# A change to a kernel

A Trainium2 kernel in Tile. Each change is traced through the code before it is run; then its result is given, and at the end why.

## The inputs

From the reference program:

~~~python
D_MODEL = 1024
BATCH = 1
SEQ = 2048
DEPTH = 1
PLE_DIM = 256
D_RG = D_MODEL // 2
RG_BLOCKS = 8
RG_BLOCK = D_RG // RG_BLOCKS
CONV_WIDTH = 4
RG_C = 8.0
D_HG = D_MODEL // 2
HG_HEAD_DIM = 128
HG_HEADS = D_HG // HG_HEAD_DIM
HG_CHUNK = 64
D_MIX = D_RG + D_HG
D_IN = 2 * D_RG + 4 * D_HG
EPS = 1e-6
kernel_name = "hymba_style_rglru_hgrn2_block"
_drawn_inputs = setup_inputs
def setup_inputs(seed: int = 0) -> dict:
    key = jax.random.key(seed)
    ks = jax.random.split(key, 20)
    f32 = jnp.float32
    nrm = lambda k, shape, scale: scale * jax.random.normal(k, shape, f32)
    u = jax.random.uniform(ks[10], (DEPTH, D_RG), f32, minval=0.9, maxval=0.999)
    s = u ** (1.0 / RG_C)
    rg_lambda = jnp.log(s) - jnp.log1p(-s)
    return {
        "x": jax.random.normal(ks[0], (BATCH, SEQ, D_MODEL), f32),
        "p": jax.random.normal(ks[1], (DEPTH, BATCH, SEQ, PLE_DIM), f32),
        "norm_mix_w": 1.0 + nrm(ks[2], (DEPTH, D_MODEL), 0.1),
        "w_in": nrm(ks[3], (DEPTH, D_MODEL, D_IN), D_MODEL ** -0.5),
        "conv_w": nrm(ks[4], (DEPTH, CONV_WIDTH, D_RG), CONV_WIDTH ** -0.5),
        "conv_b": nrm(ks[5], (DEPTH, D_RG), 0.01),
        "rg_wa": nrm(ks[6], (DEPTH, RG_BLOCKS, RG_BLOCK, RG_BLOCK), RG_BLOCK ** -0.5),
        "rg_ba": nrm(ks[7], (DEPTH, D_RG), 0.1),
        "rg_wx": nrm(ks[8], (DEPTH, RG_BLOCKS, RG_BLOCK, RG_BLOCK), RG_BLOCK ** -0.5),
        "rg_bx": nrm(ks[9], (DEPTH, D_RG), 0.1),
        "rg_lambda": rg_lambda,
        "hg_lb": nrm(ks[11], (DEPTH + 1, D_HG), 0.1),
        "hg_norm_w": 1.0 + nrm(ks[12], (DEPTH, HG_HEAD_DIM), 0.1),
        "w_out": nrm(ks[13], (DEPTH, D_MIX, D_MODEL), D_MIX ** -0.5),
        "ple_norm_w": 1.0 + nrm(ks[14], (DEPTH, D_MODEL), 0.1),
        "w_ple_gate": nrm(ks[15], (DEPTH, D_MODEL, D_MODEL), D_MODEL ** -0.5),
        "b_ple_gate": nrm(ks[16], (DEPTH, D_MODEL), 0.1),
        "w_ple_proj": nrm(ks[17], (DEPTH, PLE_DIM, D_MODEL), PLE_DIM ** -0.5),
        "final_norm_w": 1.0 + nrm(ks[18], (D_MODEL,), 0.1),
    }
def setup_inputs(seed=0):
    import zlib
    import numpy as np
    out = dict(_drawn_inputs(seed))
    spreads = {}
    factors = {'conv_b': 2.691,
     'rg_ba': 8.0,
     'rg_bx': 7.498,
     'hg_lb': 8.0,
     'ple_norm_w': 3.428,
     'b_ple_gate': 3.397}
    for name, (base, spread) in spreads.items():
        noise = np.random.default_rng([zlib.crc32(name.encode()), seed]).standard_normal(out[name].shape)
        drawn = base * np.exp(spread * noise) if base else spread * noise
        out[name] = __import__('jax').numpy.asarray(drawn.astype(out[name].dtype))
    for name, factor in factors.items():
        out[name] = (out[name] * factor).astype(out[name].dtype)
    return out
~~~

## The kernel

This version passes the check below.

~~~python
from contextlib import ExitStack
import concourse.bass as bass
import concourse.tile as tile
from concourse import mybir
from concourse._compat import with_exitstack
from concourse.masks import make_identity
F32 = mybir.dt.float32
F32R = mybir.dt.float32r
BF16 = mybir.dt.bfloat16
U32 = mybir.dt.uint32
AF = mybir.ActivationFunctionType
ALU = mybir.AluOpType
AX = mybir.AxisListType
UNITS = [("v", 0), ("v", 1), ("fq", 0), ("g", 0), ("a", 0), ("fq", 1), ("a", 1), ("fq", 2), ("a", 2), ("g", 1), ("a", 3),
         ("fq", 3)]
P = 128
T = 2048
D = 1024
KT = D // P
NB = 512
HT = 1024
NH = 4
EPS = 1e-6
PAD = 32
DOWN = 2.0 ** -64
V_CONVW, V_CONVB, V_BA, V_BX, V_LAM, V_LB0, V_LB1, V_HGN = 0, 16, 20, 24, 28, 32, 36, 40
NV = 41
@with_exitstack
def hymba_block(ctx: ExitStack, tc: tile.TileContext, x, xT, pT, w_in, vecs, rg_w, w_out, w_gate,
                w_ple, rows, out):
    nc = tc.nc
    PSUM = bass.MemoryType.PSUM
    const = ctx.enter_context(tc.tile_pool(name="const", bufs=1))
    ps = ctx.enter_context(tc.tile_pool(name="ps", bufs=1, space=PSUM))
    dram = ctx.enter_context(tc.tile_pool(name="dram", bufs=1, space=bass.MemoryType.DRAM))
    def pj(name):
        return ps.tile([P, NB], F32, tag="pj", name=name, bufs=3)
    def tp(name):
        return ps.tile([P, NB], F32, tag="tp", name=name, bufs=2)
    def gl(name):
        return ps.tile([P, NB], F32, tag="gl", name=name, bufs=3)
    lohi = (slice(0, 64), slice(64, P))
    y_dram = [[dram.tile([P, KT, NB], F32, name=f"y_dram{i}_{b}") for b in range(2)] for i in range(2)]
    p2 = ctx.enter_context(ExitStack())
    p1 = ctx.enter_context(ExitStack())
    p1r = ctx.enter_context(ExitStack())
    uT = p1.enter_context(tc.tile_pool(name="uT", bufs=1))
    wst = p1.enter_context(tc.tile_pool(name="wst", bufs=2))
    c1 = p1.enter_context(tc.tile_pool(name="c1", bufs=1))
    ap = p1.enter_context(tc.tile_pool(name="ap", bufs=1))
    bp = p1r.enter_context(tc.tile_pool(name="bp", bufs=1, side="right"))
    def bcast_row(i, name, pool):
        t = pool.tile([P, D], F32, name=name)
        nc.sync.dma_start(t, rows[i:i + 1, :].broadcast_to([P, D]))
        return t
    def split(hi, lo, src, lo_eng):
        nc.scalar.activation(hi, src, AF.Identity)
        lo_eng.tensor_tensor(lo, src, hi.bitcast(F32), ALU.subtract)
    def load_split(hi, lo, src, lo_eng, pool, tag, bufs, name):
        raw = pool.tile(list(hi.shape), F32, tag=tag, name=f"raw_{name}", bufs=bufs)
        nc.sync.dma_start(raw, src)
        split(hi, lo, raw, lo_eng)
    def mm3(acc, lh, ll, rh, rl, first, last):
        nc.tensor.matmul(acc, lhsT=lh, rhs=rh, start=first, stop=False)
        nc.tensor.matmul(acc, lhsT=lh, rhs=rl, start=False, stop=False)
        nc.tensor.matmul(acc, lhsT=ll, rhs=rh, start=False, stop=last)
    halo = c1.tile([P, NH, 3], F32, name="halo")
    nc.gpsimd.memset(halo, 0.0)
    h_last = c1.tile([P, NH], F32, name="h_last")
    nc.scalar.activation(h_last, halo[:, :, 0], AF.Identity)
    ident = const.tile([P, P], F32, name="ident")
    make_identity(nc, ident)
    neg_half = const.tile([P, 4], F32, name="neg_half")
    nc.gpsimd.memset(neg_half, -0.5)
    vec = const.tile([P, NV], F32, name="vec")
    nw = const.tile([P, KT], F32, name="nw")
    ones = const.tile([P, P], F32, name="ones")
    nc.gpsimd.memset(ones, 1.0)
    warm = tp("warm")
    for _ in range(12):
        nc.tensor.matmul(warm[:, 0:P], lhsT=ones, rhs=ones, start=True, stop=True)
    keep = bp.tile([P, NH, P], F32, name="keep")
    nc.gpsimd.memset(keep, 1.0)
    nc.gpsimd.affine_select(out=keep, in_=keep, pattern=[[0, NH], [1, P]], compare_op=ALU.is_ge, fill=0.0,
                            base=0, channel_multiplier=-1)
    sc_buf = [bp.tile([P, NH, P], F32, name=f"sc_buf{i}") for i in range(2)]
    d1 = bp.tile([P, NB], F32, name="d1")
    for t in sc_buf + [d1]:
        nc.gpsimd.memset(t, 0.0)
    up = bp.tile([P, 1], F32, name="up")
    nc.gpsimd.memset(up[0:64], 1.0 / DOWN)
    nc.gpsimd.memset(up[64:P], 1.0)
    state = [bp.tile([P, P], F32, name=f"state{j}") for j in range(NH)]
    e_last = bp.tile([P, NH], F32, name="e_last")
    sp8 = c1.tile([P, NH], F32, name="sp8")
    nsp8 = c1.tile([P, NH], F32, name="nsp8")
    lb = bp.tile([P, NH], F32, name="lb")
    omlb = bp.tile([P, NH], F32, name="omlb")
    def small_vectors():
        nc.sync.dma_start(vec, vecs[:, 0:NV])
        lam = vec[:, V_LAM:V_LAM + NH]
        c = [c1.tile([P, NH], F32, name=f"c{i}") for i in range(5)]
        nc.vector.tensor_scalar(c[0], lam, -1.0, 0.0, ALU.mult, ALU.max)
        nc.vector.tensor_scalar(c[1], lam, 0.0, None, ALU.min)
        nc.vector.tensor_tensor(c[1], c[1], c[0], ALU.subtract)
        nc.vector.scalar_tensor_tensor(c[1], lam, 0.0, c[0], ALU.max, ALU.add)
        nc.scalar.activation(c[2], c[1], AF.Exp, scale=-1.0)
        nc.vector.tensor_scalar(c[3], c[2], 2.0, None, ALU.add)
        nc.vector.reciprocal(c[3], c[3])
        nc.vector.tensor_tensor(c[2], c[2], c[3], ALU.mult)
        nc.vector.tensor_tensor(c[3], c[2], c[2], ALU.mult)
        nc.vector.tensor_scalar(c[4], c[3], 1.0 / 17, 1.0 / 15, ALU.mult, ALU.add)
        for n in (13, 11, 9, 7, 5, 3, 1):
            nc.vector.tensor_tensor(c[4], c[4], c[3], ALU.mult)
            nc.vector.tensor_scalar(c[4], c[4], 1.0 / n, None, ALU.add)
        nc.vector.tensor_tensor(c[4], c[4], c[2], ALU.mult)
        nc.vector.scalar_tensor_tensor(c[4], c[4], 2.0, c[0], ALU.mult, ALU.add)
        nc.vector.tensor_scalar(sp8, c[4], 8.0, None, ALU.mult)
        nc.vector.tensor_scalar(nsp8, c[4], -8.0, None, ALU.mult)
        l0, l1 = vec[:, V_LB0:V_LB0 + NH], vec[:, V_LB1:V_LB1 + NH]
        nc.vector.tensor_tensor(c[0], l0, l1, ALU.max)
        nc.vector.tensor_tensor(c[1], l0, c[0], ALU.subtract)
        nc.vector.tensor_tensor(c[2], l1, c[0], ALU.subtract)
        nc.scalar.activation(c[1], c[1], AF.Exp)
        nc.scalar.activation(c[2], c[2], AF.Exp)
        nc.vector.tensor_tensor(c[2], c[1], c[2], ALU.add)
        nc.vector.reciprocal(c[2], c[2])
        nc.vector.tensor_tensor(lb, c[1], c[2], ALU.mult)
        nc.vector.tensor_scalar(omlb, lb, -1.0, 1.0, ALU.mult, ALU.add)
    g_hi = c1.tile([P, 2 * NH, P], F32R, name="g_hi")
    g_lo = c1.tile([P, 2 * NH, P], F32R, name="g_lo")
    def load_gates():
        raw = ap.tile([P, 2 * NH, P], F32, tag="th", name="g_raw")
        for b in range(2):
            nc.sync.dma_start(raw[b * 64:(b + 1) * 64], rg_w)
        split(g_hi, g_lo, raw, nc.vector)
    def width(tag):
        return PAD if tag[0] in "pf" else 1
    def inv_rms(pool, ss, tag):
        ms = pool.tile([P, width(tag)], F32, tag="ms", name=f"ms_{tag}", bufs=2)[:, 0:1]
        if ss.shape[1] > 1:
            nc.vector.tensor_reduce(ms, ss, AX.X, ALU.add)
            ss = ms
        nc.vector.tensor_scalar(ms, ss, 1.0 / D, EPS, ALU.mult, ALU.add)
        rs = pool.tile([P, width(tag)], F32, tag="rs", name=f"rs_{tag}", bufs=2)[:, 0:1]
        nc.gpsimd.tensor_tensor(rs, ms, neg_half[:, 0:1], ALU.pow)
        return rs
    def rms_scale(pool, src, tag, junk):
        ss = pool.tile([P, width(tag)], F32, tag="ss", name=f"ss_{tag}", bufs=2)[:, 0:1]
        nc.scalar.activation(junk, src, AF.Square, accum_out=ss)
        return inv_rms(pool, ss, tag)
    def resident(src, n, pool, kt, name, raw_pool, raw_tags):
        his, los = [], []
        for k in range(kt):
            his.append(pool.tile([P, NB], F32R, tag=f"hi{k}_{n}", name=f"{name}_hi{k}_{n}"))
            los.append(pool.tile([P, NB], F32R, tag=f"lo{k}_{n}", name=f"{name}_lo{k}_{n}"))
            rp, tag, bufs = raw_tags[k] if isinstance(raw_tags[k], tuple) else (raw_pool, raw_tags[k], 1)
            load_split(his[k], los[k], src[k * P:(k + 1) * P, n * NB:(n + 1) * NB],
                       nc.vector if k % 2 else nc.gpsimd, rp, tag, bufs, f"{name}{k}_{n}")
        return his, los
    def transpose_blocks(dst, src):
        for i in range(4):
            for j in range(4):
                nc.vector.transpose(dst[32 * j:32 * j + 32, :, 32 * i:32 * i + 32],
                                    src[32 * i:32 * i + 32, :, 32 * j:32 * j + 32])
    orders = ((("v", 0), ("v", 1), ("a", 0), ("fq", 0), ("g", 0), ("a", 1), ("fq", 1), ("a", 2), ("fq", 2), ("a", 3),
               ("fq", 3), ("g", 1)),
              (("v", 0), ("v", 1), ("a", 0), ("fq", 0), ("g", 0), ("a", 1), ("fq", 1), ("a", 2), ("fq", 2), ("fq", 3),
               ("g", 1), ("a", 3)))
    later = []
    clock = [0]
    def after(n, fn):
        later.append((clock[0] + n, fn))
    def run_due(everything=False):
        for e in list(later):
            if everything or e[0] <= clock[0]:
                later.remove(e)
                e[1]()
    def tick():
        clock[0] += 1
        run_due()
    u_hi, u_lo = [[None, None] for _ in range(2)], [[None, None] for _ in range(2)]
    def load_xc(hf, tt):
        xc = ap.tile([P, KT, P], F32, tag=("xa", "xc", "ga", "i")[tt % 4], name=f"xcm_{hf}_{tt}")
        nc.sync.dma_start(xc, xT[hf * 8 + tt])
        return xc
    def x_rms(hf, tt, pool=None):
        nm = f"{hf}_{tt}"
        if pool:
            xt = bp.tile([P, D], F32, tag="gb", name=f"xt_{nm}", bufs=2)
        else:
            xt = ap.tile([P, D], F32, tag=("th", "r")[tt % 2], name=f"xt_{nm}")
        nc.sync.dma_start(xt, x[hf * HT + tt * P:hf * HT + (tt + 1) * P, :])
        return rms_scale(pool or ap, xt, nm, ap.tile([P, D], BF16, tag="xh", name=f"junk_{nm}", bufs=2))
    def prep_u(hf, tt, rs=None):
        b, c0 = tt // 4, (tt % 4) * P
        if u_hi[hf][b] is None:
            u_hi[hf][b] = uT.tile([P, KT, NB], F32R, tag=f"uh{b}", name=f"uh_{hf}_{b}")
            u_lo[hf][b] = uT.tile([P, KT, NB], F32R, tag=f"ul{b}", name=f"ul_{hf}_{b}")
        nm = f"{hf}_{tt}"
        rs = rs or x_rms(hf, tt)
        xc = load_xc(hf, tt)
        dg = ap.tile([P, P], F32, tag="xl", name=f"dg_{nm}", bufs=2)
        nc.vector.tensor_scalar(dg, ident, rs, None, ALU.mult)
        pr = (gl if hf and tt >= 4 else tp)(f"rs_{nm}")[:, 0:P]
        nc.tensor.matmul(pr, lhsT=ones, rhs=dg, start=True, stop=True)
        step = 4 if hf == 0 else KT
        for k0 in range(0, KT, step):
            ks = slice(k0, k0 + step)
            for k in range(k0, k0 + step):
                nc.vector.scalar_tensor_tensor(xc[:, k], xc[:, k], nw[:, k:k + 1], pr, ALU.mult, ALU.mult)
            split(u_hi[hf][b][:, ks, c0:c0 + P], u_lo[hf][b][:, ks, c0:c0 + P], xc[:, ks], nc.vector)
    wv = []
    def load_w(hf, n, between=None, raw_pool=None, *raw_tags):
        hi = wst.tile([P, KT, 256], F32R, tag="whi", name=f"whi_{hf}_{n}", bufs=2)
        lo = wst.tile([P, KT, 256], F32R, tag="wlo", name=f"wlo_{hf}_{n}", bufs=2)
        for q in range(4):
            s = slice(2 * q, 2 * q + 2)
            load_split(hi[:, s], lo[:, s], w_in[n][:, s], nc.vector if raw_pool and q % 2 else nc.gpsimd,
                       raw_pool or wst, *(raw_tags[q // 2] if raw_pool else ("wraw", 2)), f"w_{hf}_{n}_{q}")
            if between:
                between(q)
        return hi, lo
    start = []
    def begin():
        nc.sync.dma_start(nw, vecs[:, NV:NV + KT])
        def part(tt):
            xc = load_xc(0, tt)
            uh, ul = (bp.tile([P, KT, P], F32R, name=f"u{g}_first{tt}") for g in ("h", "l"))
            start.append([uh, ul])
            for k0 in range(0, KT, 2):
                ks = slice(k0, k0 + 2)
                for k in range(k0, k0 + 2):
                    nc.vector.tensor_scalar(xc[:, k], xc[:, k], nw[:, k:k + 1], None, ALU.mult)
                split(uh[:, ks], ul[:, ks], xc[:, ks], nc.vector)
        part(0)
        def between(q):
            if q == 1:
                part(1)
        wv.append(load_w(0, 0, between, bp, ("on", 4), ("on", 4)))
        wv.append(load_w(0, 1, None, bp, ("kn", 2), ("q", 2)))
        for tt in range(4):
            if tt < 2:
                prep_u(0, 2 + tt)
            else:
                start[tt - 2].append(x_rms(0, tt - 2, bp))
    def half(hf):
        def project(w, half, b, name):
            acc = pj(name)
            cs = slice(half * P, (half + 1) * P)
            for k in range(KT):
                mm3(acc, w[0][:, k, cs], w[1][:, k, cs], u_hi[hf][b][:, k, :], u_lo[hf][b][:, k, :], k == 0, k == KT - 1)
            return acc
        def silu_into(dst, acc):
            nc.scalar.activation(dst, acc, AF.Sigmoid)
            nc.vector.tensor_tensor(dst, acc, dst, ALU.mult)
        v_pair = [None, None]
        gate_b = [None] * NH
        waiting = []
        def v_tiles(w, pair, t2):
            if t2 == 0:
                v_pair[pair] = bp.tile([P, HT // P, 256], F32, tag="v", name=f"v_{hf}_{pair}", bufs=2)
            acc = pj(f"v_{hf}_{pair}_{t2}")
            unscaled = hf == 0 and t2 == 0
            for i in range(2):
                b, c0 = t2 // 2, (2 * (t2 % 2) + i) * P
                if unscaled:
                    uh, ul = start[i][:2]
                else:
                    uh, ul = (u[hf][b][:, :, c0:c0 + P] for u in (u_hi, u_lo))
                o = acc[:, i * 256:(i + 1) * 256]
                for k in range(KT):
                    mm3(o, uh[:, k], ul[:, k], w[0][:, k, :], w[1][:, k, :], k == 0, k == KT - 1)
            dst = v_pair[pair][:, 2 * t2:2 * t2 + 2, :]
            if unscaled:
                for i in range(2):
                    nc.scalar.activation(dst[:, i], acc[:, i * 256:(i + 1) * 256], AF.Identity, scale=start[i][2])
            else:
                nc.scalar.activation(dst, acc.rearrange("p (a c) -> p a c", a=2), AF.Identity)
            tick()
        def unit_g(w, pair):
            gt = [bp.tile([P, HT], F32, tag="gb", name=f"gb_{hf}_{2 * pair + i}", bufs=2) for i in range(2)]
            for b in range(2):
                for i in range(2):
                    acc = project(w, i, b, f"g_{hf}_{pair}_{i}_{b}")
                    silu_into(gt[i][:, b * NB:(b + 1) * NB], acc)
                    if b == 1:
                        gate_b[2 * pair + i] = gt[i]
                    tick()
        def unit_a(w, j):
            nm = f"{hf}_{j}"
            xa = ap.tile([P, HT + 3], F32, tag="xa", name=f"xa_{nm}")
            xc = ap.tile([P, HT], F32, tag="xc", name=f"xc_{nm}")
            ga = ap.tile([P, HT], F32, tag="ga", name=f"ga_{nm}")
            r = ap.tile([P, HT], F32, tag="r", name=f"r_{nm}")
            i_ = ap.tile([P, HT], F32, tag="i", name=f"i_{nm}")
            is_ = ap.tile([P, HT], F32, tag="th", name=f"is_{nm}")
            nc.vector.tensor_copy(xa[:, 0:3], halo[:, j, :])
            def gates(b, xp):
                s = slice(b * NB, (b + 1) * NB)
                for c in range(2):
                    pg = gl(f"rg_{nm}_{b}_{c}")
                    nc.tensor.matmul(pg, lhsT=g_hi[:, 2 * j + c, :], rhs=xp[c], start=True, stop=False)
                    nc.tensor.matmul(pg, lhsT=g_lo[:, 2 * j + c, :], rhs=xp[c], start=False, stop=True)
                    for dst, vb, h in ((r, V_BA, lohi[c]), (is_, V_BX, lohi[1 - c])):
                        nc.scalar.activation(dst[h, s], pg[h], AF.Sigmoid, bias=vec[h, vb + j:vb + j + 1])
                if b == 1:
                    recur()
            def recur():
                nc.vector.tensor_copy(halo[:, j, :], xa[:, HT:HT + 3])
                for c in range(2):
                    nc.vector.tensor_copy(i_[lohi[c]], is_[lohi[1 - c]])
                th = ap.tile([P, HT], F32, tag="th", name=f"th_{nm}")
                nc.vector.tensor_tensor(i_, i_, xc, ALU.mult)
                nc.scalar.activation(th, r, AF.Tanh, scale=sp8[:, j:j + 1])
                nc.scalar.activation(r, r, AF.Exp, scale=nsp8[:, j:j + 1])
                nc.scalar.activation(xc, r, AF.Square)
                nc.vector.scalar_tensor_tensor(th, xc, 1.0, th, ALU.add, ALU.mult)
                nc.scalar.activation(th, th, AF.Sqrt)
                if hf == 0:
                    nc.vector.memset(th[:, 0:1], 1.0)
                nc.vector.tensor_tensor(i_, i_, th, ALU.mult)
                nc.vector.tensor_tensor_scan(r, r, i_, h_last[:, j:j + 1], ALU.mult, ALU.add)
                nc.vector.tensor_copy(h_last[:, j:j + 1], r[:, HT - 1:HT])
                nc.vector.tensor_tensor(ga, ga, r, ALU.mult)
                for b in range(2):
                    nc.sync.dma_start(y_dram[hf][b][:, j, :], ga[:, b * NB:(b + 1) * NB])
            for b in range(2):
                s = slice(b * NB, (b + 1) * NB)
                acc = project(w, 0, b, f"xa_{nm}_{b}")
                nc.scalar.activation(xa[:, 3 + b * NB:3 + (b + 1) * NB], acc, AF.Identity)
                cw = vec[:, V_CONVW + 4 * j:V_CONVW + 4 * j + 4]
                nc.vector.tensor_scalar(xc[:, s], xa[:, b * NB:b * NB + NB], cw[:, 0:1],
                                        vec[:, V_CONVB + j:V_CONVB + j + 1], ALU.mult, ALU.add)
                for q in range(1, 4):
                    nc.vector.scalar_tensor_tensor(xc[:, s], xa[:, b * NB + q:b * NB + q + NB], cw[:, q:q + 1],
                                                   xc[:, s], ALU.mult, ALU.add)
                xp = [ap.tile([P, NB], F32R, tag=("xh", "xl")[c], name=f"xp{c}_{nm}_{b}", bufs=2) for c in range(2)]
                for c in range(2):
                    m, o = lohi[c], lohi[1 - c]
                    nc.scalar.activation(xp[c][m], xc[m, s], AF.Identity)
                    nc.vector.tensor_tensor(xp[c][o], xc[m, s], xp[c][m].bitcast(F32), ALU.subtract)
                after(3, lambda b=b, xp=xp: gates(b, xp))
                tick()
                acc = project(w, 1, b, f"ga_{nm}_{b}")
                silu_into(ga[:, s], acc)
                tick()
        def unit_b(w, j, b):
            nm = f"{hf}_{j}_{b}"
            first = hf == 0 and b == 0
            acc = project(w, 0, b, f"f_{nm}")
            f = bp.tile([P, NB], F32, tag="f", name=f"f_{nm}", bufs=1)
            kn = bp.tile([P, NB], F32, tag="kn", name=f"kn_{nm}", bufs=2)
            nc.scalar.activation(f, acc, AF.Sigmoid)
            nc.scalar.activation(kn, acc, AF.Sigmoid, scale=-1.0)
            nc.vector.tensor_scalar(f, f, omlb[:, j:j + 1], lb[:, j:j + 1], ALU.mult, ALU.add)
            nc.vector.tensor_copy(d1[:, 0::64], f[:, 0::64])
            nc.vector.memset(f[:, 0::64], 0.0)
            cp = bp.tile([P, NB], F32, tag="cp", name=f"cp_{nm}", bufs=1)
            nc.vector.tensor_tensor_scan(cp, f, d1, 0.0, ALU.mult, ALU.add)
            rc = bp.tile([P, NB], F32, tag="rc", name=f"rc_{nm}", bufs=1)
            nc.vector.reciprocal(rc, cp)
            cv = cp.rearrange("p (n h c) -> p n h c", n=4, h=2)
            rv = rc.rearrange("p (n h c) -> p n h c", n=4, h=2)
            mid = bp.tile([P, 4, 1], F32, tag="mid", name=f"mid_{nm}", bufs=2)
            rmid = bp.tile([P, 4, 1], F32, tag="rmid", name=f"rmid_{nm}", bufs=2)
            nc.vector.tensor_copy(mid, cv[:, :, 0, 63:64])
            nc.vector.tensor_scalar(rmid, rv[:, :, 0, 63:64], DOWN, None, ALU.mult)
            dec = bp.tile([P, 4, 1], F32, tag="dec", name=f"dec_{nm}", bufs=2)
            if not first:
                nc.vector.tensor_tensor(dec[:, 0], e_last[:, j:j + 1], mid[:, 0], ALU.mult)
            nc.vector.tensor_tensor(dec[:, 1:4], cv[:, 0:3, 1, 63:64], mid[:, 1:4], ALU.mult)
            nc.vector.tensor_copy(e_last[:, j:j + 1], cv[:, 3, 1, 63:64])
            nc.vector.tensor_tensor(cv[:, :, 0, :], cv[:, :, 0, :], rmid.broadcast_to([P, 4, 64]), ALU.mult)
            nc.vector.tensor_tensor(rv[:, :, 0, :], rv[:, :, 0, :], mid.broadcast_to([P, 4, 64]), ALU.mult)
            nc.vector.scalar_tensor_tensor(kn, kn, omlb[:, j:j + 1], rc, ALU.mult, ALU.mult)
            tick()
            acc = project(w, 1, b, f"q_{nm}")
            q = bp.tile([P, NB], F32, tag="q", name=f"q_{nm}", bufs=2)
            nc.scalar.activation(q, acc, AF.Sigmoid)
            nc.vector.scalar_tensor_tensor(q, acc, P ** -0.5, q, ALU.mult, ALU.mult)
            nc.vector.tensor_tensor(q, q, cp, ALU.mult)
            vt = v_pair[j // 2]
            hc = slice((j % 2) * P, (j % 2) * P + P)
            cs = [slice(n * P, (n + 1) * P) for n in range(4)]
            def scores():
                psc = gl(f"sc_{nm}")
                for c in cs:
                    nc.tensor.matmul(psc[:, c], lhsT=kn[:, c], rhs=q[:, c], start=True, stop=True)
                sc = sc_buf[(2 * j + b) % 2]
                nc.vector.copy_predicated(sc, keep.bitcast(U32), psc.rearrange("p (n t) -> p n t", n=4))
                pk = tp(f"kT_{nm}")
                for c in cs:
                    nc.tensor.transpose(pk[:, c], kn[:, c], ident)
                kT = bp.tile([P, NB], F32, tag="kT", name=f"kT_{nm}", bufs=2)
                nc.scalar.activation(kT, pk, AF.Identity)
                after(1, lambda: states(sc, kT))
            def states(sc, kT):
                pds = gl(f"ds_{nm}")
                for n, c in enumerate(cs):
                    nc.tensor.matmul(pds[:, c], lhsT=kT[:, c], rhs=vt[:, 4 * b + n, hc], start=True, stop=True)
                sps = []
                for n, c in enumerate(cs):
                    if first and n == 0:
                        nc.vector.tensor_copy(state[j], pds[:, c])
                        sps.append(None)
                    else:
                        sp = bp.tile([P, P], F32, tag="sp", name=f"sp_{nm}_{n}", bufs=4)
                        nc.scalar.activation(sp, state[j], AF.Identity, scale=dec[:, n])
                        nc.vector.tensor_tensor(state[j], pds[:, c], sp, ALU.add)
                        sps.append(sp)
                after(1 if hf and j == 3 else 2, lambda: outputs(sc, sps))
            def outputs(sc, sps):
                po = gl(f"o_{nm}")
                for n, c in enumerate(cs):
                    nc.tensor.matmul(po[:, c], lhsT=sc[:, n, :], rhs=vt[:, 4 * b + n, hc], start=True,
                                     stop=sps[n] is None)
                    if sps[n] is not None:
                        nc.tensor.matmul(po[:, c], lhsT=q[:, c], rhs=sps[n], start=False, stop=True)
                pv = po.rearrange("p (n v) -> p n v", n=4)
                on = bp.tile([P, 4, P], F32, tag="on", name=f"on_{nm}", bufs=4)
                nc.scalar.activation(on, pv, AF.Square, scale=up)
                ms = bp.tile([P, 4], F32, tag="ms", name=f"ms_{nm}", bufs=2)
                nc.vector.tensor_reduce(ms, on, AX.X, ALU.add)
                nc.vector.tensor_scalar(ms, ms, 1.0 / P, EPS, ALU.mult, ALU.add)
                rs = bp.tile([P, 4, 1], F32, tag="rsb", name=f"rs_{nm}", bufs=2)
                nc.gpsimd.tensor_tensor(rs[:, :, 0], ms, neg_half, ALU.pow)
                nc.vector.tensor_scalar(rs, rs, up, None, ALU.mult)
                nc.vector.tensor_tensor(on, pv, rs.broadcast_to([P, 4, P]), ALU.mult)
                after(1, lambda: finish(on))
            def finish(on):
                if gate_b[j] is None:
                    after(1, lambda: finish(on))
                    return
                pt = tp(f"oT_{nm}")
                for n, c in enumerate(cs):
                    nc.tensor.transpose(pt[:, c], on[:, n, :], ident)
                yb = bp.tile([P, NB], F32, tag="yb", name=f"yb_{nm}", bufs=1)
                nc.vector.scalar_tensor_tensor(yb, pt, vec[:, V_HGN:V_HGN + 1], gate_b[j][:, b * NB:(b + 1) * NB],
                                               ALU.mult, ALU.mult)
                nc.sync.dma_start(y_dram[hf][b][:, NH + j, :], yb)
            after(3 if b else 2, scores)
            tick()
        for n, (kind, j) in enumerate(orders[hf]):
            if kind == "v" and j == 0:
                if hf == 0:
                    begin()
                    tiles = ((), (4, 5), (6, 7), (0, 1))
                else:
                    wv[:] = [load_w(1, 0), load_w(1, 1)]
                    tiles = ((4, 5), (6, 7), (), ())
                for t2 in range(4):
                    for tt in tiles[t2]:
                        prep_u(hf, tt, *(start[tt][2:] if hf == 0 and tt < 2 else ()))
                    for pair in range(2):
                        v_tiles(wv[pair], pair, t2)
                if hf == 0:
                    small_vectors()
                    load_gates()
            elif kind == "fq":
                w = load_w(hf, UNITS.index((kind, j)))
                for b in range(2):
                    unit_b(w, j, b)
            elif kind == "g":
                if hf == 0 and j == 1:
                    for n in range(2):
                        after(2 + n, lambda n=n: (prep_u(1, 2 * n), prep_u(1, 2 * n + 1)))
                unit_g(load_w(hf, UNITS.index((kind, j))), j)
            elif kind == "a":
                if hf == 1 and j == 3:
                    after(1, load_wo)
                unit_a(load_w(hf, UNITS.index((kind, j))), j)
    wo, wpl, wg, wop, first, pw_bc = [], [], [], [], [], []
    def load_y(tt, pool, bufs, raw_pool, raw_tag):
        ts = slice(tt * P, (tt + 1) * P)
        yh = pool.tile([P, KT, P], F32R, tag="yh", name=f"yh_{tt}", bufs=bufs)
        yl = pool.tile([P, KT, P], F32R, tag="yl", name=f"yl_{tt}", bufs=bufs)
        src = y_dram[tt // 8][tt // 4 % 2][:, :, (tt % 4) * P:(tt % 4 + 1) * P]
        for g in range(2):
            gs = slice(4 * g, 4 * g + 4)
            load_split(yh[:, gs], yl[:, gs], src[:, gs], nc.gpsimd, raw_pool, raw_tag, 2, f"y_{tt}_{g}")
        if tt % 4 == 0:
            h = wop[0].tile([P, D], F32, tag="h", name=f"h_{tt}")
        else:
            h = pool.tile([P, D], F32, tag="h", name=f"h_{tt}", bufs=3)
        nc.sync.dma_start(h, x[ts, :])
        return yh, yl, h
    def load_wo():
        p1r.close()
        wop.append(p2.enter_context(tc.tile_pool(name="wop", bufs=1, side="right", reuse_waits="tile")))
        for n in range(2):
            his, los = [], []
            for g in range(2):
                raw = wst.tile([P, 4, NB], F32, tag=("whi", "wlo")[g], name=f"wo_raw{n}_{g}", bufs=2)
                nc.sync.dma_start(raw, w_out[g * NB:(g + 1) * NB, n * NB:(n + 1) * NB].rearrange(
                    "(k p) c -> p k c", p=P))
                for k in range(4):
                    his.append(wop[0].tile([P, NB], F32R, name=f"wo_hi{n}_{g}_{k}"))
                    end = 24 if n == 1 and g == 1 and k == 3 else 0
                    los.append(wop[0].tile([P, NB + end], F32R, name=f"wo_lo{n}_{g}_{k}")[:, 0:NB])
                    split(his[-1], los[-1], raw[:, k], nc.vector if k % 2 else nc.gpsimd)
            wo.append((his, los))
            if n == 0:
                first.extend(load_y(0, wop[0], 1, wst, "wraw"))
                pw_bc.append(bcast_row(1, "pw_bc", wop[0]))
    half(0)
    half(1)
    run_due(True)
    p1.close()
    tmp = p2.enter_context(tc.tile_pool(name="tmp", bufs=1, reuse_waits="tile"))
    wplp, wgp0, wgp1 = (p2.enter_context(tc.tile_pool(name=n, bufs=1, reuse_waits="tile"))
                        for n in ("wplp", "wgp0", "wgp1"))
    def out_proj(tt, n, yh, yl, h):
        ns = slice(n * NB, (n + 1) * NB)
        acc = pj(f"o2_{tt}_{n}")
        for k in range(KT):
            mm3(acc, yh[:, k, :], yl[:, k, :], wo[n][0][k], wo[n][1][k], k == 0, k == KT - 1)
        nc.vector.tensor_tensor(h[:, ns], acc, h[:, ns], ALU.add)
    def normed(tt, h):
        u2 = tmp.tile([P, D], F32, tag="u2", name=f"u2_{tt}")
        rs = rms_scale(tmp, h, f"p_{tt}", u2)
        nc.vector.scalar_tensor_tensor(u2, h, rs, pw_bc[0], ALU.mult, ALU.mult)
        u2T = wop[0].tile([P, KT, P], F32, tag=("yh", "yl")[tt % 2], name=f"u2T_{tt}")
        transpose_blocks(u2T, u2.rearrange("t (k d) -> t k d", k=KT))
        return u2T
    def gate(tt, uh, ul, h):
        ts = slice(tt * P, (tt + 1) * P)
        ph = tmp.tile([P, 2, P], F32R, tag="ph", name=f"ph_{tt}")
        pl = tmp.tile([P, 2, P], F32R, tag="pl", name=f"pl_{tt}")
        load_split(ph, pl, pT[:, ts].rearrange("(k p) t -> p k t", p=P), nc.gpsimd, tmp, "raw", 2, f"p_{tt}")
        pps = []
        for n in range(2):
            pp = gl(f"pp_{tt}_{n}")
            for k in range(2):
                mm3(pp, ph[:, k, :], pl[:, k, :], wpl[n][0][k], wpl[n][1][k], k == 0, k == 1)
            pps.append(pp)
        pieces = ((0, NB), (NB, NB + 256), (NB + 256, D)) if tt == NT - 1 else ((0, NB), (NB, D))
        ss = tmp.tile([P, PAD], F32, tag="ss3", name=f"ss3_{tt}", bufs=2)
        for i, (c0, c1) in enumerate(pieces):
            n, ns = c0 // NB, slice(c0, c1)
            cs = slice(c0 - n * NB, c1 - n * NB)
            acc = pj(f"g2_{tt}_{i}")[:, cs]
            for k in range(KT):
                mm3(acc, uh[:, k, :], ul[:, k, :], wg[n][0][k][:, cs], wg[n][1][k][:, cs], k == 0, k == KT - 1)
            gt = tmp.tile([P, NB], F32, tag="gt", name=f"gt_{tt}_{i}", bufs=2)[:, cs]
            nc.vector.tensor_tensor(gt, acc, gb_bc[:, ns], ALU.add)
            nc.scalar.activation(gt, gt, AF.Sigmoid)
            nc.vector.tensor_tensor(gt, pps[n][:, cs], gt, ALU.mult)
            nc.vector.tensor_tensor(h[:, ns], h[:, ns], gt, ALU.add)
            nc.scalar.activation(gt, h[:, ns], AF.Square, accum_out=ss[:, i:i + 1])
        rs = inv_rms(tmp, ss[:, 0:len(pieces)], f"f_{tt}")
        if tt < NT - 1:
            nc.vector.scalar_tensor_tensor(h, h, rs, fw_bc, ALU.mult, ALU.mult)
            nc.sync.dma_start(out[ts, :], h)
        else:
            nc.vector.scalar_tensor_tensor(h[:, 0:NB], h[:, 0:NB], rs, fw_bc[:, 0:NB], ALU.mult, ALU.mult)
            nc.sync.dma_start(out[ts, 0:NB], h[:, 0:NB])
            nc.vector.scalar_tensor_tensor(h[:, NB:D], h[:, NB:D], rs, fw_bc[:, NB:D], ALU.mult, ALU.mult)
            nc.sync.dma_start(out[ts, NB:D], h[:, NB:D])
    def split_u2(tt, last):
        tags = ("yh", "yl") if last else ("uh", "ul")
        uh, ul = (tmp.tile([P, KT, P], F32R, tag=g, name=f"u2{g}_{tt}", bufs=2 if last else 1) for g in tags)
        for g in range(2):
            gs = slice(4 * g, 4 * g + 4)
            split(uh[:, gs], ul[:, gs], u2T[tt][:, gs], nc.vector)
        return uh, ul
    NT = T // P
    ys, hs, u2T, parts = {0: first}, {}, {}, {}
    for tt in range(NT + 2):
        if tt < NT:
            yh, yl, hs[tt] = ys.pop(tt) if tt in ys else load_y(tt, tmp, 2, tmp, "raw")
            if tt == 0:
                ys[1] = load_y(1, tmp, 2, tmp, "raw")
                wpl = [resident(w_ple, n, wplp, 2, "wpl", wgp0, [f"{p}{4 - n}_0" for p in ("lo", "hi")])
                       for n in range(2)]
                wg = [resident(w_gate, n, p, KT, "wg", p, [f"{q}_{n}" for q in ("lo7", "hi7", "lo6", "hi6", "lo5")]
                               + 3 * [(tmp, "gt", 2)]) for n, p in enumerate((wgp0, wgp1))]
                gb_bc = bcast_row(2, "gb_bc", wgp1)
                fw_bc = bcast_row(3, "fw_bc", wgp1)
            for n in range(2):
                out_proj(tt, n, yh, yl, hs[tt])
            u2T[tt] = normed(tt, hs[tt])
            if tt == NT - 1:
                parts[tt - 1] = split_u2(tt - 1, True)
        elif tt == NT:
            parts[tt - 1] = split_u2(tt - 1, True)
        if tt >= 2:
            gate(tt - 2, *parts[tt - 2], hs[tt - 2])
        if 1 <= tt < NT - 1:
            parts[tt - 1] = split_u2(tt - 1, False)
def _layout(inp):
    import numpy as np
    g = {k: np.asarray(v) for k, v in inp.items()}
    col = lambda v: np.ascontiguousarray(v.reshape(-1, P).T)
    swap = lambda v: np.roll(v, 64, axis=0)
    gates = (g["rg_wa"][0], g["rg_wx"][0])
    rg_w = np.stack([np.concatenate([gates[n % 2][n], gates[1 - n % 2][n]], axis=1) for n in range(8)], axis=1)
    w = g["w_in"][0].reshape(KT, P, 3072)
    xa, ga, q, f, v, gg = (i * 512 for i in range(6))
    cols = {"v": lambda j: (v + 2 * j * P, v + (2 * j + 1) * P), "g": lambda j: (gg + 2 * j * P, gg + (2 * j + 1) * P),
            "fq": lambda j: (f + j * P, q + j * P), "a": lambda j: (xa + j * P, ga + j * P)}
    blocks = [cols[kind](j) for kind, j in UNITS]
    w_in = np.stack([np.concatenate([w[:, :, a:a + P], w[:, :, b:b + P]], axis=2).transpose(1, 0, 2)
                     for a, b in blocks])
    conv = g["conv_w"][0].reshape(4, NH, P).transpose(2, 1, 0).reshape(P, 16)
    vecs = np.concatenate([conv, col(g["conv_b"][0]), col(g["rg_ba"][0]), swap(col(g["rg_bx"][0])),
                           col(g["rg_lambda"][0]), col(g["hg_lb"][0]), col(g["hg_lb"][1]),
                           col(g["hg_norm_w"][0]), col(g["norm_mix_w"][0])], axis=1)
    rows = np.stack([g["norm_mix_w"][0], g["ple_norm_w"][0], g["b_ple_gate"][0], g["final_norm_w"]])
    return {
        "x": g["x"][0], "xT": g["x"][0].reshape(T // P, P, KT, P).transpose(0, 3, 2, 1), "pT": g["p"][0, 0].T, "w_in": w_in, "vecs": vecs, "rg_w": rg_w,
        "w_out": g["w_out"][0], "w_gate": g["w_ple_gate"][0], "w_ple": g["w_ple_proj"][0],
        "rows": rows,
    }
def kernel(**inputs):
    import numpy as np
    import concourse.bacc as bacc
    from concourse.bass_utils import run_bass_kernel_spmd as run
    nc = bacc.Bacc("TRN2", target_bir_lowering=False, num_devices=1, dynamic_dma_scratch_size=1024)
    arrays, args = {}, []
    for name, a in _layout(inputs).items():
        a = np.ascontiguousarray(a)
        arrays[f"in_{name}"] = a
        args.append(nc.dram_tensor(f"in_{name}", a.shape, mybir.dt.from_np(a.dtype), kind="ExternalInput").ap())
    args.append(nc.dram_tensor("out_0", (T, D), F32, kind="ExternalOutput").ap())
    with tile.TileContext(nc, schedule_with_timeline_sim=True) as tc:
        hymba_block(tc, *args)
    r = run(nc, [arrays], core_ids=[0])
    return r.results[0]["out_0"].reshape(1, T, D)
~~~

## The check

Each version is built for the chip and then run in the instruction-level simulator with its race detector on. The run must end, and the outputs must be finite and agree with the reference within bounds. A version can fail by a data race, a semaphore race, a deadlock, NaN or inf, wrong values, a read of memory that it has not written, or a refusal by the build. The simulator fills memory that was never written with NaN and refuses most reads of bytes that still belong to an earlier tile. Tile gives a tile its slot at its first write; tiles of one tag take their slots in the order in which the code first writes them, while other ready work may be reordered; a deadlock over slots is found when the kernel is built. The race detector takes semaphore waits and drains, with what follows from them, as order. Queue order serves between TensorE's matmuls and transposes, except in the row-tile case below; on another engine it does not order a compute instruction's write after an earlier compute instruction's read, whatever the distance. It also counts as data races, when nothing orders them, two engines on one PSUM bank and 32-partition quadrant, reads included; two matmuls from different row tiles of one tiling mode into one bank and quadrant; and two Pool instructions in which different Q7 cores both read or both write the same 16 partitions, the cores being counted from each operand's start partition. A wait on an engine's compute instruction covers its earlier compute instructions. Most reads of SBUF or PSUM bytes last written under another tensor's name are refused, padding included.

## Change 1, to the kernel above

~~~diff
--- before.py
+++ after.py
@@ -439,7 +439,7 @@
                 nc.vector.scalar_tensor_tensor(yb, pt, vec[:, V_HGN:V_HGN + 1], gate_b[j][:, b * NB:(b + 1) * NB],
                                                ALU.mult, ALU.mult)
                 nc.sync.dma_start(y_dram[hf][b][:, NH + j, :], yb)
-            after(3 if b else 2, scores)
+            after((3 if hf and j == 3 else 4) if b else 2, scores)
             tick()
         for n, (kind, j) in enumerate(orders[hf]):
             if kind == "v" and j == 0:
~~~

### Trace

1. The diff has one hunk, the last `after(...)` of `unit_b`. For b=1, `scores` is now due 4 ticks later instead of 3, except for hf=1, j=3, which keeps 3. For b=0 it stays 2. Code order changes for users of `kn` (2 slots), `q` (2), `sp` (4), `on` (4), the PSUM tags `gl` (3) and `tp` (2), `v` (2), and the persistent `sc_buf[(2*j+b)%2]`, which is `sc_buf[b]`. No shape or operand changes.

2. Clock of one fq unit starting at c: ticks reach c+1..c+4. `scores(j,0)` is appended at clock c+1 and runs at c+3, `states` at c+4, `outputs` at c+6. `scores(j,1)` is appended at clock c+3. It ran at c+6, with states at c+7 and outputs at c+9; it now runs at c+7, with states at c+8 and outputs at c+10.

3. Half 0: the fq units are 12 or 8 ticks apart, as g and a units take 4 each. With 8 between them the next `scores(.,1)` comes at c+15, after `outputs` at c+10. The next b=1 `q` is written between c+11 and c+12, also later. Nothing inverts on `sc_buf[1]` here.

4. Half boundary: fq3 starts at c, g1 ends at c+8, `v_tiles` pair 0 ticks c+9, and pair 1 writes its new `v` tile before tick c+10. `outputs(3,1)` now comes at c+10 and reads the old pair 1. Can that block? The writer waits for a slot while the reader is later in code. The reader needs `gl`, `sc`, `sp` and `q`, none of which depends on the new `v` tile, so ready work can overtake. This place closes.

5. Half 1: `("fq", 2), ("fq", 3)` are adjacent. Let fq2 start at c and fq3 at c+4. `scores(2,1)` takes 4 ticks: appended at c+3, due c+7. `scores(3,1)` keeps 3: appended at clock c+7, due c+10. `scores(3,0)` is due c+7.

6. Is `kn` a cycle? `kn(3,1)` is first written between c+6 and c+7, and `scores(2,1)` now reads `kn(2,1)` at c+7. That reader needs `q(2,1)`, `kn(2,1)`, `gl` and `tp`, none fed by `kn(3,1)`. It can be scheduled first, so no cycle arises here.

7. `states(2,1)` runs at c+8 and appends `outputs(2,1)` for c+10. `states(3,0)`, also at c+8, appends `outputs(3,0)` for c+9 by `1 if hf and j == 3`. At tick c+10, `for e in list(later)` goes in append order: `scores(3,1)` was appended at clock c+7, before `outputs(2,1)` at c+8. So `scores(3,1)` is traced first. Formerly `outputs(2,1)` stood at c+9, ahead of it.

8. Both use `sc_buf[1]`: (2*2+1)%2 = 1 and (2*3+1)%2 = 1. The trace now has `nc.vector.copy_predicated(sc, ...)` of head 3 before `lhsT=sc[:, n, :]` in head 2's outputs. It is one persistent tile, so head 2 depends on head 3's copy and would use head 3's scores. Taken alone, that is wrong values.

9. Can the schedule get that far? `scores(3,1)` reads `q(3,1)`, whose first write needs one of two `q` slots. Those are held by `q(2,1)`, read by `outputs(2,1)`, and `q(3,0)`, read by `outputs(3,0)`. If any freed slot may be taken, `outputs(3,0)` could free one.

10. `outputs(3,0)` needs `sp(3,0)_0..3`. The tag `sp` has `bufs=4`, and the code writes the four `sp(2,1)` tiles first at c+8, then those of (3,0). Every slot is therefore held by `sp(2,1)_n` until the matmul `rhs=sps[n]` of `outputs(2,1)`. That matmul follows the `start=True` matmul into the same `po` columns, which reads `sc_buf[1]`.

11. The chain closes: `sp(3,0)` waits for `outputs(2,1)`; that waits for the `copy_predicated` of `scores(3,1)`; that needs `psc` from `q(3,1)`; `q(3,1)` waits for `q(2,1)`, released by `outputs(2,1)`, or `q(3,0)`, released by `outputs(3,0)`, which waits for `sp(3,0)`. In addition `gl` tiles are first written in code order, so `po(2,1)` follows `psc(3,1)`. Reordering ready work cannot break this.

12. Remaining places: `on` has 4 slots and `finish` only moves by a tick; `load_wo` comes at the last a unit, after fq3 and g1. Neither adds an earlier fault.

13. Ranking: the slot cycle is certain and is found at the build, before any value could be computed. The wrong scores of step 8 would only appear if the cycle did not exist. The forecast is a deadlock.

Verdict before the run: it deadlocks (chance of passing: 3 in 100).

### Result

The version deadlocked.

~~~text
DeadlockException: Deadlock detected!
Tile q_1_3_1_5307 (needed by I-5308, InstActivation from kernel.py::380) is waiting for a slot of tag 'q' of pool 'bp' (bufs=2); all of that tag's slots are held by q_1_2_1_5076, q_1_3_0_5187.
Tile sp_1_3_0_0_5333 (needed by I-5334, InstActivation from kernel.py::409) is waiting for a slot of tag 'sp' of pool 'bp' (bufs=4); all of that tag's slots are held by sp_1_2_1_0_5316, sp_1_2_1_1_5319, sp_1_2_1_2_5322, sp_1_2_1_3_5325.
Tile raw_wg7_0_5962 (needed by I-5963, InstDMACopy from kernel.py::61) is waiting for a slot of tag 'gt' of pool 'tmp' (bufs=2); all of that tag's slots are held by raw_wg5_0_5950, raw_wg6_0_5956.
Tile h_5_6743 (needed by I-6744, InstDMACopy from kernel.py::486) is waiting for a slot of tag 'h' of pool 'tmp' (bufs=3); all of that tag's slots are held by h_1_5892, h_2_6188, h_3_6373.
Tile yh_3_6363 (needed by I-6367, InstActivation from kernel.py::57) is waiting for a slot of tag 'yh' of pool 'tmp' (bufs=2); all of that tag's slots are held by yh_1_5882, yh_2_6178.
Tile raw_p_1_6454 (needed by I-6455, InstDMACopy from kernel.py::61) is waiting for a slot of tag 'raw' of pool 'tmp' (bufs=2); all of that tag's slots are held by raw_y_3_0_6365, raw_y_3_1_6369.
If the tiles on a line above must be live at the same time, raise bufs= for their tag or give some of them another tag.
  line 626, in kernel: with tile.TileContext(nc, schedule_with_timeline_sim=True) as tc:
~~~

## Trying a fix

Step 11 found it: `q_1_3_1_5307` waits behind `q_1_2_1_5076` and `q_1_3_0_5187`, and `sp_1_3_0_0_5333` behind the four `sp_1_2_1_*` tiles. With `sc_buf[1]` shared by the two heads as it is, a repair must trace `outputs(2,1)` of half 1 before `scores(3,1)`; only head 2's fourth tick there breaks that.

~~~diff
--- before.py
+++ after.py
@@ -440,5 +440,5 @@
                                                ALU.mult, ALU.mult)
                 nc.sync.dma_start(y_dram[hf][b][:, NH + j, :], yb)
-            after((3 if hf and j == 3 else 4) if b else 2, scores)
+            after((3 if hf and j >= 2 else 4) if b else 2, scores)
             tick()
         for n, (kind, j) in enumerate(orders[hf]):
~~~

With 3 ticks for head 2 in half 1, `scores(2,1)` comes at c+6 and `outputs(2,1)` at c+9, ahead of `scores(3,1)` at c+10, so the `q` and `sp` slots free as before. The units of half 0 and heads 0 and 1 of half 1 keep the longer delay and have eight or more ticks before the next fq unit. The new reader of old `v` at the half boundary remains, but the deadlock message lists no tile of it. No slot count changes; a fault hidden until simulation is the small risk. Chance of passing: 91 in 100.

The patched version passed the check.

The run confirms that the slot cycle is gone and that delay 4 holds for half 0 and for heads 0 and 1 of half 1, the half boundary included; the patched version was not run on a chip. The patch cures the fault by restoring the trace order. It gives up the extra tick for head 2 of half 1.

## Why change 1 failed

A tile whose tag's slots can be released only by work that depends on that tile never gets one, and reordering ready work cannot help. This comes from the slot rules, with dependencies on a persistent tile following code order. Before the change the uniform delay of 3 for b=1 kept the safe order: in half 1, head 2's b=1 `outputs` came due one tick before head 3's b=1 `scores`.

On a chip. The build stops while the instructions are being ordered, so no program exists and nothing reaches a chip.

The trace in hindsight. The forecast was right. Steps 7 to 11 decided it.

Step 2 gives its clocks for any fq unit, which is false for head 3 of half 1. There `outputs` comes one tick after `states`, and `scores(3,1)` keeps its delay of 3. Counted from that unit's own start, `outputs(3,0)` is due at tick 5 and `scores(3,1)` at tick 6. Steps 5 and 7 use the right clocks, so the forecast does not suffer.

The patched version still uses delay 4 for half 0 and for heads 0 and 1 of half 1, which bears out steps 3 and 4. The wrong scores of step 8 come from the same inversion. They were not run, and the patched version does not have that inversion.

To carry over. When a deferred callback's delay changes, list the due clocks and append order wherever the callbacks of two units overlap. Then check every shared persistent buffer and every tag slot held across the swapped pair.
